# A change to a kernel

A Trainium2 kernel in raw Bass. Each change is traced through the code before it is run; then its result is given, and at the end why.

## The inputs

From the reference program:

~~~python
D_MODEL = 2048
BATCH = 1
SEQ = 256
DEPTH = 1
HG_HEADS = 8
HG_KDIM = 128
HG_VDIM = 128
HG_QF = HG_HEADS * HG_KDIM
HG_WIDTH = HG_HEADS * HG_VDIM
HG_CHUNK = 64
AT_HEADS = 16
AT_KV_HEADS = 2
AT_HEAD_DIM = 64
AT_GROUP = AT_HEADS // AT_KV_HEADS
AT_WIDTH = AT_HEADS * AT_HEAD_DIM
AT_KV_WIDTH = AT_KV_HEADS * AT_HEAD_DIM
WINDOW = 128
BLOCK = 128
D_FF = 4 * D_MODEL
EPS = 1e-6
SPLIT_SIZES = (HG_QF, HG_QF, HG_WIDTH, HG_WIDTH, AT_WIDTH, AT_KV_WIDTH, AT_KV_WIDTH, D_MODEL, D_MODEL)
D_IN = sum(SPLIT_SIZES)
N_DIFF_HEADS = 8
DIFF_QK_DIM = 64
DIFF_V_DIM = 2 * DIFF_QK_DIM
N_DSA_HEADS = 8
DSA_HEAD_DIM = 128
N_IDX_HEADS = 16
IDX_DIM = 64
INDEX_TOPK = 256
D_FF_2 = ((8 * D_MODEL // 3 + 255) // 256) * 256
ROPE_THETA = 500000.0
ROPE_FRACTION = 4
Q_BLOCK = 128
ADA_CHUNKS = 6
RMS_EPS = 1e-6
DIFF_Q = N_DIFF_HEADS * 2 * DIFF_QK_DIM
DIFF_K = N_DIFF_HEADS * 2 * DIFF_QK_DIM
DIFF_V = N_DIFF_HEADS * DIFF_V_DIM
DSA_Q = N_DSA_HEADS * DSA_HEAD_DIM
IDX_K = IDX_DIM
def setup_inputs(seed=0):
    out = dict(first_inputs(seed))
    for name, value in second_inputs(seed + 1).items():
        if name != "x":
            out[name + "_2"] = value
    return out
def setup_inputs(seed=0):
    import zlib
    import numpy as np
    out = dict(_drawn_inputs(seed))
    spreads = {}
    factors = {'q_norm': 3.48,
     'k_norm': 3.366,
     'sinks': 6.792,
     'g_attn_pre_2': 3.259,
     'g_attn_post_2': 4.676,
     'g_ffn_pre_2': 3.479,
     'g_ffn_post_2': 4.841,
     'lambda_q1_2': 64.0,
     'lambda_k1_2': 200.0,
     'lambda_q2_2': 4.103,
     'g_diff_sub_2': 5.543}
    for name, (base, spread) in spreads.items():
        noise = np.random.default_rng([zlib.crc32(name.encode()), seed]).standard_normal(out[name].shape)
        drawn = base * np.exp(spread * noise) if base else spread * noise
        out[name] = __import__('jax').numpy.asarray(drawn.astype(out[name].dtype))
    for name, factor in factors.items():
        out[name] = (out[name] * factor).astype(out[name].dtype)
    return out
~~~

## The kernel

This version passes the check below. Parts that the changes do not touch are left out, as marked.

~~~python
from contextlib import ExitStack
import numpy as np
import concourse.bass as bass
from concourse import mybir
F32 = mybir.dt.float32
F32R = mybir.dt.float32r
I32 = mybir.dt.int32
ACT = mybir.ActivationFunctionType
ALU = mybir.AluOpType
AX = mybir.AxisListType
P = 128
T = 256
# ... lines 13 to 18 left out
SC = 3 * P
QT = (slice(0, P), slice(P, SC))
KEYS = (P, T)
Z_HQ, Z_HF, Z_HI, Z_HG, Z_AQ, Z_AK, Z_AV, Z_AK_RAW, Z_MIX = 0, 8, 16, 24, 32, 40, 42, 43, 32
Z_DQ, Z_DK, Z_DV, Z_SQ, Z_SK, Z_SV, Z_IQ, Z_IKW, Z_IK, Z_FF2 = 0, 8, 16, 24, 32, 33, 34, 42, 43, 32
# ... lines 24 to 29 left out
    def __init__(self, before, steps, wide=None):
# ... lines 31 to 74 left out
def build(nc, x, norm_mix, w_in, lb_logits, hg_norm, q_norm, k_norm, sinks, w_hg_out, w_at_out,
# ... lines 76 to 84 left out
    with ctx:
# ... lines 86 to 176 left out
        tok = at("tok", [P, 2, 2, P], F32, 172)
# ... lines 178 to 196 left out
        ps = ctx.enter_context(nc.psum_tensor("ps", [P, 8, 512], F32))
        sems = {}
        def sem(name):
            if name not in sems:
                sems[name] = ctx.enter_context(nc.semaphore(name))
            return sems[name]
# ... lines 203 to 335 left out
        ropes = ([(Z_IQ + 2 * j, 2, 0) for j in range(4)] + [(Z_SK, 1, 1), (Z_IK, 1, 0)]
# ... lines 337 to 342 left out
        def half(m):
            return slice(64 * (m % 2), 64 * (m % 2) + 64)
# ... lines 345 to 361 left out
        def _(pe):
# ... lines 363 to 396 left out
                        k = 2 * h + kk
                        hi, lo = lhs(k, i * P), lhs(k, T + i * P)
                        w = slice(512 * kk, 512 * kk + 512)
                        nc.tensor.matmul(sums, hi, wh[:, slot, w], start=k == 0, stop=False)
                        nc.tensor.matmul(sums, hi, wl[:, slot, w], start=False, stop=False)
                        mm = nc.tensor.matmul(sums, lo, wh[:, slot, w], start=False, stop=k == 2 * last + 1)
                    if i:
                        mm.then_inc(half_used, 1)
                    elif h == last:
                        mm.then_inc(across_done, 1)
                for h in range(last + 1 - apart):
                    weights(h)
                    tokens(h, 0)
                    tokens(h, 1)
                    if h in after:
                        after[h]()
                for i in range(2):
                    for h in range(last + 1 - apart, last + 1):
                        if i == 0:
                            weights(h)
                        tokens(h, i)
            FULL = [(0, P), (P, P), (2 * P, P), (3 * P, P)]
            def from_hs(n, k):
                return hs[:, k, :]
            def ff_part(k, c0):
                return ff[:, k, c0:c0 + P]
            def factors_across():
                pe.wait_ge(sem("row_diagonal"), 2)
                pe.wait_ge(sem("hs_lo"), ND * FILL_FFN + 12)
                for i in range(2):
                    mm = nc.tensor.matmul(ps[:, bank(LF1.step + 1, 0), i * P:(i + 1) * P], ones[:], turned_r[:, i, :],
                                          start=True, stop=True)
                mm.then_inc(sem("norm_summed"), 1)
            def out_turn(q):
                pe.wait_ge(across_summed, 2 * q + 2)
                for i in range(2):
                    for a in range(2):
                        k = 4 * q + 2 * i + a
                        for t in range(2):
                            mm = nc.tensor.transpose(ps[:, (4, 6, 0, 2)[q] + i, a * T + t * P:a * T + (t + 1) * P],
                                                     x_rows[:, t, k * P:(k + 1) * P], ident[:])
                    mm.then_inc(sem("rows_turned"), 1)
            def rows_turn(f, j, tokens=(0, 1)):
                src, b = (a_rows, f_rows)[f], 4 * f + j % 4
                if j >= 4:
                    pe.wait_ge(sem("hs_value"), ND * f + 2 * (j - 4) + 2)
                for i in tokens:
                    pe.wait_ge(sem("rows_normed"), 8 * f + 4 * i + j // 2 + 1)
                    for a in range(2):
                        mm = nc.tensor.transpose(ps[:, b, a * T + i * P:a * T + (i + 1) * P],
                                                 src[:, i, (2 * j + a) * P:(2 * j + a + 1) * P], ident[:])
                    if i:
                        mm.then_inc(sem("rows_turned"), 1)
            def rows_turns(f):
                rows_turn(f, 0, (0,))
                rows_turn(f, 1, (0,))
                rows_turn(f, 0, (1,))
                rows_turn(f, 1, (1,))
                rows_turn(f, 2)
            def turn_after(f, j):
                return lambda: rows_turn(f, j)
            def pair_sums(ns, b, part=None):
                for n in part or ns:
                    _, kind, row, _ = pair_norms[n]
                    pe.wait_ge(sem("pair_squared"), n + 1)
                    for a in range(2):
                        c = 18 - 2 * (row + a)
                        mm = nc.tensor.matmul(ps[0:20, b, 0:T], sel[:, kind, c:c + 20], psq[:, n % 2, a, :],
                                              start=(n == ns[0] and a == 0), stop=(n == ns[-1] and a == 1))
                    mm.then_inc(sem("pair_summed"), 1)
            def pair_spreads(ns, banks, part=None):
                pe.wait_ge(sem("set_inverted"), PN_SETS.index(ns) + 1)
                for i, n in enumerate(ns):
                    if part is not None and n not in part:
                        continue
                    if i >= len(banks):
                        pe.wait_ge(sem("pair_normed"), n - len(banks) + 1)
                    for a in range(2):
                        c = P * (pair_norms[n][2] + a)
                        mm = nc.tensor.matmul(ps[:, banks[i % len(banks)], a * T:(a + 1) * T],
                                              spread[:, c:c + P], factors[:], start=True, stop=True)
                    mm.then_inc(sem("pair_spread"), 1)
            def first_turn(j):
                pe.wait_ge(sem("x_normed"), 2 * (j // 2) + 2)
                if j >= 4:
                    pe.wait_ge(sem("hs_lo"), 2 * (j - 4) + 2)
                for a in range(2):
                    for t in range(2):
                        mm = nc.tensor.transpose(ps[:, 4 + j % 4, a * T + t * P:a * T + (t + 1) * P],
                                                 xn[:, t, (2 * j + a) * P:(2 * j + a + 1) * P], ident[:])
# ... lines 487 to 498 left out
                first_turn(j)
            step(0, 0, 0, 0, FULL, from_hs, split=(sem("hs_lo"), 0),
                 after=dict([(h, first_turn_after(4 + h)) for h in range(4)] + [(5, vectors_turn)]))
            pe.wait_ge(sem("hs_lo"), ND)
            pe.wait_ge(sem("cols_ready"), 3)
            step(4, 0, 1, 0, FULL, from_hs)
            def normed_part(k, c0):
                return hs[:, k, c0:c0 + P]
            for s in range(2, 4):
                step(4 * s, 0, s, 0, FULL, from_hs)
            for d in range(2):
                pe.wait_ge(tile_summed, 20 + 4 * d)
                across(d, 16 + 4 * d, 4, 4 * d, normed_part)
            for s in range(6, 10):
                if s < 8:
                    pe.wait_ge(sem("v_ready"), 2 * s - 10)
                step(4 * s, 0, s - 2, 0, FULL, from_hs)
            def query_sums():
                pe.wait_ge(tile_summed, 4 * 9 + 4)
                pair_sums(PN_Q, 4)
            step(40, 0, 8, 0, FULL[:2], from_hs, after={3: query_sums})
            def hg_turn(h):
                e = h % 4
                pe.wait_ge(sem("hg_prepared"), 4 * h + 4)
                if h == 0:
                    pe.wait_ge(sem("pair_normed"), 4)
                else:
                    pe.wait_ge(sem("hg_tok"), h)
                    pe.wait_ge(sem("hg_att"), h)
                for i in range(2):
                    mm = nc.tensor.transpose(ps[:, 4, i * P:(i + 1) * P], ed[:, e, i * P:(i + 1) * P], ident[:])
                mm.then_inc(sem("hg_turned"), 1)
                for i in range(2):
                    mm = nc.tensor.matmul(ps[:, 5, i * P:(i + 1) * P], eb[:, e, i * P:(i + 1) * P],
                                          ea[:, e, i * P:(i + 1) * P], start=True, stop=True)
                mm.then_inc(sem("hg_scored"), 1)
            def hg_states(h):
                pe.wait_ge(sem("hg_tok"), h + 1)
                if h:
# ... lines 538 to 548 stand in the diff
            def hg_out(h):
                pe.wait_ge(sem("hg_att"), h + 1)
                pe.wait_ge(sem("hg_state"), 3 * (h + 1))
                if h:
                    pe.wait_ge(sem("hg_out"), h)
                o = ps[:, 7, 0:T]
                for i in range(2):
                    nc.tensor.matmul(o[:, i * P:(i + 1) * P], z[:, Z_HI + h, i * P:(i + 1) * P], att[:, h % 2, i * P:(i + 1) * P],
                                     start=True, stop=False)
                    for c in range(max(1, 2 * i), 2 * i + 2):
                        mm = nc.tensor.matmul(o[:, 64 * c:64 * c + 64], st[:, h % 2, c - 1, :],
                                              ec[:, h % 4, 64 * c:64 * c + 64], start=False, stop=c == 2 * i + 1)
                mm.then_inc(sem("hg_mixed"), 1)
# ... lines 562 to 567 stand in the diff
                mm.then_inc(sem("keys_doubled"), 1)
            def values_turn():
                pe.wait_ge(sem("hg_out"), 8)
                for kt in range(2):
                    mm = nc.tensor.transpose(ps[:, 7, kt * P:(kt + 1) * P], z[:, Z_AV, kt * P:(kt + 1) * P], ident[:])
                mm.then_inc(sem("v_turned"), 1)
            def swa_scores(u):
                g, heads = unit_heads(u)
                pe.wait_ge(sem("pair_normed"), 9)
                if u:
                    pe.wait_ge(SWA["masked"], 2 * u)
                for j, m in enumerate(heads):
                    for qt in range(2):
                        mm = nc.tensor.matmul(ps[:, 4 + j, QT[qt]],
                                              z[half(m), Z_AQ + 2 * g + m // 2, qt * P:(qt + 1) * P],
                                              z[half(m), Z_AK + g // 2, 0:KEYS[qt]], start=True, stop=True)
                    mm.then_inc(SWA["scored"], 1)
            def swa_turn(u):
                pe.wait_ge(SWA["weighted"], 4 * (u + 1))
                if u:
                    pe.wait_ge(sem("swa_out_lo"), u)
                for j in range(2):
                    for i in range(3):
                        mm = nc.tensor.transpose(ps[:, 6 + j, i * P:(i + 1) * P],
                                                 smw1[:, u % 4, j, i * P:(i + 1) * P], ident[:])
                    mm.then_inc(SWA["turned"], 1)
            def swa_mix(u):
                g, heads = unit_heads(u)
                pe.wait_ge(sem("v_ready"), 5)
                pe.wait_ge(SWA["pt_ready"], 2 * (u + 1))
                for j, m in enumerate(heads):
                    dst = ps[half(m), 6, 0:T]
                    v = vt1[:, :, 64 * (g // 2):64 * (g // 2) + 64]
                    w = pt1[:, 2 * (u % 2) + j, :]
                    nc.tensor.matmul(dst[:, 0:P], v[:, 0, :], w[:, 0:P], start=True, stop=True)
                    nc.tensor.matmul(dst[:, P:T], v[:, 0, :], w[:, P:2 * P], start=True, stop=False)
                    mm = nc.tensor.matmul(dst[:, P:T], v[:, 1, :], w[:, 2 * P:3 * P], start=False, stop=True)
                    mm.then_inc(SWA["mixed"], 1)
            def heads_of_first(n):
# ... lines 607 to 672 left out
                if d in (0, 2):
                    pe.wait_ge(sem("hs_lo"), ND * FILL_MIXED + (12, 16)[d // 2])
                across(18 + d, L4.panel + 4 * d, 4, (4, 6, 0, 2)[d], mixed_part,
                       split=(sem("hs_lo"), ND * FILL_MIXED) if d == 0 else None,
                       after={2: out_turn_after(d - 1) if d else mixed_turn_after(3)})
            def ffn_chunk(c):
                t = LF1.step + 4 * c
                for s in range(4):
                    if s < 2:
                        pe.wait_ge(across_summed, 8 * c + 4 + 4 * s)
                    if (c, s) == (0, 0):
                        pe.wait_ge(sem("hs_lo"), ND * FILL_FFN + 8)
                    if (c, s) == (0, 1):
                        pe.wait_ge(sem("rooted"), 1)
                    step(LF1.panel + 4 * s, 32 * c, t + s, 0, FULL, from_hs,
                         split=(sem("hs_lo"), ND * FILL_FFN) if (c, s) == (0, 0) else None,
                         after={1: out_turn_after(3), 4: factors_across} if (c, s) == (0, 0) else {})
                pe.wait_ge(tile_summed, 4 * (t + 4) + 4)
                for d in range(4):
                    if d == 2:
                        pe.wait_ge(tile_summed, 4 * (t + 4) + 8)
                    across(22 + 4 * c + d, LF1.panel + 32 * c + 16 + 4 * d, 4, (4, 6, 0, 2)[d], ff_part,
                           split=(sem("ff_lo"), 16 * c) if d == 0 else None, apart=4 if (c, d) == (3, 3) else 0)
            for c in range(4):
                ffn_chunk(c)
            rows_turns(0)
            def index_prepare():
                pe.wait_ge(tile_summed, 4 * L8B.step + 8)
                nc.tensor.matmul(ps[:, 7, 0:T], dup[0:64, 0, :], z[0:64, Z_IKW, :], start=True, stop=True
                                 ).then_inc(sem("keys_doubled"), 1)
                for kt in range(2):
                    nc.tensor.transpose(ps[:, 6, kt * P:(kt + 1) * P], z[:, Z_SV, kt * P:(kt + 1) * P], ident[:])
                    mm = nc.tensor.transpose(ps[:, 6, 2 * P + 16 * kt:2 * P + 16 * kt + 16],
                                             z[64:80, Z_IKW, kt * P:(kt + 1) * P], ident[64:80, 64:80])
                mm.then_inc(sem("v_turned"), 1)
            def index_scores(i):
                if i == 0:
                    pe.wait_ge(sem("rope_done"), 6)
# ... lines 711 to 722 stand in the diff
                    pe.wait_ge(sem("rope_done"), 10)
                else:
                    pe.wait_ge(DSA["masked"], 2 * u)
                for j in range(2):
                    for qt in range(2):
                        mm = nc.tensor.matmul(ps[:, 4 + j, QT[qt]], z[:, Z_SQ + 2 * u + j, qt * P:(qt + 1) * P],
                                              z[:, Z_SK, 0:KEYS[qt]], start=True, stop=True)
                    mm.then_inc(DSA["scored"], 1)
            def dsa_turn(u):
                pe.wait_ge(DSA["weighted"], 4 * (u + 1))
                if u:
                    pe.wait_ge(DSA["out_hi"], u)
                for j in range(2):
                    for i in range(3):
                        mm = nc.tensor.transpose(ps[:, 6 + j, i * P:(i + 1) * P],
                                                 smw1[:, u % 4, j, i * P:(i + 1) * P], ident[:])
                    mm.then_inc(DSA["turned"], 1)
            def mix(dst, v, w):
                nc.tensor.matmul(dst[:, 0:P], v[:, 0, :], w[:, 0:P], start=True, stop=True)
                nc.tensor.matmul(dst[:, P:T], v[:, 0, :], w[:, P:2 * P], start=True, stop=False)
                return nc.tensor.matmul(dst[:, P:T], v[:, 1, :], w[:, 2 * P:3 * P], start=False, stop=True)
            def dsa_mix(u):
                pe.wait_ge(DSA["pt_ready"], 2 * (u + 1))
                for j in range(2):
                    mix(ps[:, 6, j * T:(j + 1) * T], vts, pt1[:, 2 * (u % 2) + j, :]).then_inc(DSA["mixed"], 1)
            def diff_scores(u):
                pe.wait_ge(sem("rope_done"), 16 if u < 4 else 18)
                if u:
                    pe.wait_ge(DIFF["masked"], 2 * u)
                for j in range(2):
                    for qt in range(2):
                        mm = nc.tensor.matmul(ps[:, 4 + j, QT[qt]], z[half(j), Z_DQ + u, qt * P:(qt + 1) * P],
                                              z[half(j), Z_DK + u, 0:KEYS[qt]], start=True, stop=True)
                    mm.then_inc(DIFF["scored"], 1)
            def diff_turn(u):
                pe.wait_ge(DIFF["weighted"], 4 * (u + 1))
                if u:
                    pe.wait_ge(DIFF["pt_ready"], u)
                else:
                    pe.wait_ge(DSA["out_hi"], 4)
                for i in range(3):
                    mm = nc.tensor.transpose(ps[:, 6, i * P:(i + 1) * P], smw1[:, u % 4, 0, i * P:(i + 1) * P],
                                             ident[:])
                mm.then_inc(DIFF["turned"], 1)
            def diff_mix(u):
                pe.wait_ge(DIFF["pt_ready"], u + 1)
                pe.wait_ge(sem("v_ready"), 9 if u < 4 else 11)
                if u:
                    pe.wait_ge(DIFF["out_hi"], u)
                mix(ps[:, 7, 0:T], vtd[:, :, u, :], pt1[:, u % 2, :]).then_inc(DIFF["mixed"], 1)
# ... lines 773 to 779 stand in the diff
                if n - 6 in DSA_UNITS:
                    dsa_turn(DSA_UNITS[n - 6])
                if n - 7 in DSA_UNITS:
                    dsa_mix(DSA_UNITS[n - 7])
                if n in DIFF_UNITS:
                    diff_scores(DIFF_UNITS[n])
                if n - 6 in DIFF_UNITS:
                    diff_turn(DIFF_UNITS[n - 6])
                if n - 7 in DIFF_UNITS:
                    diff_mix(DIFF_UNITS[n - 7])
                if n == 94:
                    pe.wait_ge(DIFF["masked"], 16)
                    pair_sums(PN_DIFF, 4, part=PN_DIFF[0:2])
                if n == 97:
                    pair_sums(PN_DIFF, 4, part=PN_DIFF[2:3])
                if n == 98:
                    pair_sums(PN_DIFF, 4, part=PN_DIFF[3:4])
                if n == 100:
                    pe.wait_ge(sem("spread_loaded"), 3)
                    pair_spreads(PN_DIFF, (5, 6, 7, 4))
            pe.wait_ge(across_summed, 36)
            step(L7.panel, 0, L7.step, 0, FULL, from_hs, split=(sem("hs_lo"), ND * FILL_A),
                 after={h: turn_after(0, 3 + h) for h in range(5)})
            step(L7.panel + 4, 0, L7.step + 1, 0, FULL, from_hs)
            step(L7.panel + 8, 0, L7.step + 2, 0, FULL[:2] + [(2 * P, 80)], from_hs)
            def narrow_step(i):
                p = L7N.panel + 4 * i
                if i == 0:
                    pe.wait_ge(tile_summed, 4 * L8B.step + 4)
                for h in range(8):
                    slot = (2 * p + h) % WH_SLOTS
                    pe.wait_ge(wl_ready, 2 * p + h + 9)
                    for n, (c0, m) in enumerate(FULL):
                        if h == 0 and i:
                            pe.wait_ge(sem("proj_summed"), 4 * i - 3 + n)
                        for kk in range(2):
                            k = 2 * h + kk
                            w0 = 512 * kk + c0
                            nc.tensor.matmul(ps[:, n, :], wh[:, slot, w0:w0 + m], hs[:, k, :], start=k == 0, stop=False)
# ... lines 819 to 880 left out
        def _(act):
# ... lines 882 to 1098 left out
            def hg_token(h):
                act.wait_ge(sem("hg_turned"), h + 1)
                if h >= 2:
                    act.wait_ge(sem("hg_mixed"), h - 1)
                nc.scalar.activation(tok[:, h % 2, :, :], ps[:, 4, 0:T].rearrange("p (a c) -> p a c", a=2),
# ... lines 1104 to 1106 left out
            def swa_exps(u):
                act.wait_ge(SWA["maxed"], u + 1)
                for j in range(2):
                    for qt in range(2):
                        p = smw1[:, u % 4, j, QT[qt]]
# ... lines 1112 to 1267 left out
            def index_relu(i):
                act.wait_ge(sem("idx_scored"), i + 1)
                if i >= 4:
                    act.wait_ge(sem("idx_added"), 2 * (i - 3))
                nc.scalar.activation(rl[:, i % 4, :], ps[:, 4 + i % 4, 0:SC], ACT.Relu).then_inc(sem("idx_relu"), 1)
            def exps(v, u):
                act.wait_ge(v["maxed"], u + 1)
                for j in range(2):
                    for qt in range(2):
                        p = smw1[:, u % 4, j, QT[qt]]
# ... lines 1278 to 1305 left out
            def heads_of_second(n):
                if n == 25:
                    keys_out(Z_IK, 1, 2, 7)
# ... lines 1309 to 1480 left out
        def _(dve):
# ... lines 1482 to 1551 left out
                    nc.vector.tensor_tensor(hs[:, k, T:2 * T], ts[:, k % 4, :], hs[:, k, 0:T], ALU.subtract
                                            ).then_inc(sem("hs_lo"), 1)
            def row_add(a, p_end, b, dst, src, d, r):
                if r == 0:
                    dve.wait_ge(across_done, a + 1)
                else:
                    dve.wait_ge(half_used, 2 * p_end + 4)
                c = slice(512 * d, 512 * d + 512)
                nc.vector.tensor_tensor(dst[:, r, c], src[:, r, c], ps[:, b + r, :], ALU.add).then_inc(across_summed, 1)
            def rows_add(a, p_end, b, dst, src, d):
                for r in range(2):
                    row_add(a, p_end, b, dst, src, d, r)
            def rows_gain(y, row, d, r, count):
                dve.wait_ge(sem("row_squared"), count)
                c = slice(512 * d, 512 * d + 512)
                nc.vector.tensor_tensor(y[:, r, c], y[:, r, c], row[:, c], ALU.mult).then_inc(sem("row_gained"), 1)
            def rows_reduce(i, squares, tokens=slice(0, 2)):
                dve.wait_ge(sem("row_squared"), squares)
                nc.vector.tensor_reduce(row_sum[i][:, tokens], row_sq[i].rearrange("p (r d) -> p r d", r=2)[:, tokens, :],
                                        AX.X, ALU.add).then_inc(sem("row_reduced"), 1)
            def rows_invert(i, count, tokens=slice(0, 2)):
                dve.wait_ge(sem("row_rooted"), count)
                link(nc.vector.reciprocal(row_root[i][:, tokens], row_root[i][:, tokens]))
            FIRST, OTHERS = slice(0, 1), slice(1, 2)
            FILLS = [(R_A, x_rows, a_rows, a1, mod[:, 0:ND], FILL_A), (R_F, x_back, f_rows, a2, mod[:, 48:48 + ND], FILL_F)]
            def rows_normed(f, q, r):
                i, src, dst, _, _, _ = FILLS[f]
                c = slice(512 * q, 512 * q + 512)
                nc.vector.tensor_scalar(dst[:, r, c], src[:, r, c], row_root[i][:, r:r + 1], None, ALU.mult
                                        ).then_inc(sem("rows_normed"), 1)
            def rows_value(f, j):
                _, _, _, gain, shift, fill = FILLS[f]
                dve.wait_ge(sem("rows_turned"), 8 * f + j + 9)
                for k in (2 * j, 2 * j + 1):
                    if k >= 4:
                        dve.wait_ge(sem("hs_lo"), ND * fill + k - 3)
                    nc.vector.tensor_scalar(ts[:, k % 4, :], ps[:, 4 * f + j % 4, (k % 2) * T:(k % 2 + 1) * T],
                                            gain[:, k:k + 1], shift[:, k:k + 1], ALU.mult, ALU.add
                                            ).then_inc(sem("hs_value"), 1)
            def rows_fill(f, next_half, late=None):
                fill = FILLS[f][5]
                rows_normed(f, 0, 1)
                rows_value(f, 0)
                rows_normed(f, 1, 1)
                hs_low(fill, 0)
                rows_value(f, 1)
                if late is not None:
                    feed(late, 0)
                hs_low(fill, 1)
                rows_value(f, 2)
                feed(next_half, 0)
                hs_low(fill, 2)
                rows_normed(f, 2, 1)
                rows_normed(f, 3, 1)
                feed(next_half + 1, 0)
            def rows_fill_on(f, h):
                if h < 5:
                    rows_value(f, 3 + h)
                    hs_low(FILLS[f][5], 3 + h)
            def pair_invert(ns):
                dve.wait_ge(sem("set_rooted"), PN_SETS.index(ns) + 1)
                link(nc.vector.reciprocal(rstd[0:20, 1, :], rstd[0:20, 1, :]))
                link(nc.vector.tensor_copy(factors[0:20, :], rstd[0:20, 1, :]))
                nc.vector.tensor_tensor(factors[32:52, :], rstd[0:20, 1, :], factors[0:20, :], ALU.subtract
                                        ).then_inc(sem("set_inverted"), 1)
            def pair_scale(ns, banks, part=None):
                for i, n in enumerate(ns):
                    if part is not None and n not in part:
                        continue
                    t0, _, _, gain = pair_norms[n]
                    dve.wait_ge(sem("pair_spread"), n + 1)
                    nc.vector.scalar_tensor_tensor(out=z[:, t0:t0 + 2, :], in0=z[:, t0:t0 + 2, :], scalar=gain,
                                                   in1=ps[:, banks[i % len(banks)], :].rearrange(
                                                       "p (a t) -> p a t", a=2),
                                                   op0=ALU.mult, op1=ALU.mult).then_inc(sem("pair_normed"), 1)
            nc.vector.memset(ones[:], 1.0).then_inc(sem("consts_set"), 1)
            nc.vector.memset(eps, EPS).then_inc(sem("consts_set"), 1)
            nc.vector.memset(half_pi, float(np.pi / 2)).then_inc(sem("consts_set"), 1)
            nc.vector.memset(m8[:, 0, 0:2], 0.0).then_inc(wl_ready, 2 * RAW_SLOTS)
            nc.vector.memset(m8[:, 0, 2:4], 0.0).then_inc(half_used, WH_SLOTS)
            nc.vector.memset(m8[:, 0, 4:6], 0.0).then_inc(tile_summed, 8)
            nc.vector.memset(m8[:, 0, 6:8], 0.0).then_inc(ada_used, 4)
            nc.vector.memset(m8[:, 1, 0:2], 0.0).then_inc(ada_folded, 1)
            dve.wait_ge(sem("x_rooted"), 1)
            link(nc.vector.reciprocal(x_root, x_root))
# ... lines 1637 to 1745 left out
                        total(8, 0, 1, z[:, Z_AV, :], inc=3)
                    feed(8 * s + h + 4, 0)
                    if (s, h) == (6, 3):
                        dve.wait_ge(sem("hg_func"), 1)
                        for j in range(8):
                            f = z[:, Z_HF + j, :]
                            nc.vector.tensor_scalar(f, f, omlb[:, j:j + 1], lbc[:, j:j + 1], ALU.mult, ALU.add
                                                    ).then_inc(sem("hg_forget"), 1)
                    if (s, h) == (7, 2):
                        dve.wait_ge(sem("hg_func"), 3)
                        k8 = z[:, Z_HF:Z_HF + 8, :]
                        nc.vector.tensor_scalar(k8, k8, -1.0, 1.0, ALU.mult, ALU.add).then_inc(sem("hg_key"), 1)
                        dve.wait_ge(sem("masks_loaded"), 48)
                    if s == 7 and h in (3, 4, 5, 6):
                        for j in (2 * h - 6, 2 * h - 5):
                            nc.vector.tensor_tensor_scan(cum[:, j, :], scan1[:], cum[:, j, :], 0.0, ALU.mult, ALU.add
                                                         ).then_inc(sem("hg_cum"), 1)
                    if (s, h) == (7, 7):
                        dve.wait_ge(sem("hg_cum"), 8)
                        hg_shift(0, 4)
                    if (s, h) == (8, 2):
                        nc.vector.memset(att[:], 0.0).then_inc(sem("att_cleared"), 1)
                        hg_decay(0, 4, 4)
                        dve.wait_ge(sem("hg_key"), 1)
                    if s == 8 and h in (3, 4, 5, 6):
                        hg_products(h - 3)
                    if (s, h) == (9, 0):
                        link(nc.vector.memset(factors[:].bitcast(F32), 0.0))
                    if (s, h) == (10, 4):
                        pair_invert(PN_Q)
                if s < 10:
                    for n in range(4):
                        total(s - 2, 0, n, z[:, 4 * s + n, :])
            def hg_mask(h):
                dve.wait_ge(sem("hg_scored"), h + 1)
                if h >= 2:
                    dve.wait_ge(sem("hg_mixed"), h - 1)
                nc.vector.copy_predicated(att[:, h % 2, :], hmask[:], ps[:, 5, 0:T]).then_inc(sem("hg_att"), 1)
# ... lines 1784 to 1790 stand in the diff
                        dve.wait_ge(sem("hg_state"), 3 * h + c)
                        ins = nc.vector.scalar_tensor_tensor(
                            out=st[:, h % 2, c, :], in0=st[:, h % 2, c - 1, :],
                            scalar=dl[:, h % 4, c:c + 1], in1=kv, op0=ALU.mult, op1=ALU.add)
                    ins.then_inc(sem("hg_state"), 1)
            def hg_store(h):
                dve.wait_ge(sem("hg_mixed"), h + 1)
                nc.vector.tensor_copy(z[:, Z_HI + h, :], ps[:, 7, 0:T]).then_inc(sem("hg_out"), 1)
            def swa_mask(u):
                g, heads = unit_heads(u)
                b = u % 4
                if u >= 4:
                    dve.wait_ge(SWA["turned"], 2 * (u - 3))
                for j, m in enumerate(heads):
                    dve.wait_ge(SWA["scored"], 2 * u + j + 1)
                    slope = float(np.float32(2.0) ** np.float32(-8.0 * (4 * g + m + 1) / 16))
                    nc.vector.scalar_tensor_tensor(out=smw1[:, b, j, :], in0=mask[:], scalar=-slope,
                                                   in1=ps[:, 4 + j, 0:SC], op0=ALU.mult, op1=ALU.add
                                                   ).then_inc(SWA["masked"], 1)
                dve.wait_ge(SWA["masked"], 2 * u + 2)
                m3, e3 = (a[:, b, :].rearrange("p (m a) -> p m a", a=2) for a in (mx4, es4))
                for qt in range(2):
                    nc.vector.tensor_reduce(m3[:, :, qt], smw1[:, b, :, QT[qt]], AX.X, ALU.max
                                            ).then_inc(SWA["peaked"], 1)
                dve.wait_ge(SWA["peaked"], 2 * u + 2)
                sk = sink_b[:, 2 * u:2 * u + 2].unsqueeze(2).to_broadcast([P, 2, 2])
                link(nc.vector.tensor_tensor(m3, m3, sk, ALU.max))
                link(nc.vector.tensor_tensor(e3, sk, m3, ALU.subtract))
                nc.vector.tensor_scalar(nmx4[:, b, :], mx4[:, b, :], -1.0, None, ALU.mult).then_inc(SWA["maxed"], 1)
            def swa_weigh(u):
                b = u % 4
                dve.wait_ge(SWA["expd"], 5 * (u + 1))
                link(nc.vector.tensor_tensor(su4[:, b, :], su4[:, b, :], es4[:, b, :], ALU.add))
                link(nc.vector.reciprocal(rs4[:, b, :], su4[:, b, :]))
                for j in range(2):
                    for qt in range(2):
                        p = smw1[:, b, j, QT[qt]]
                        i = 2 * j + qt
# ... lines 1829 to 1971 left out
            for q in range(4):
                rows_normed(0, q, 0)
# ... lines 1974 to 1995 left out
            def index_add(i):
                dve.wait_ge(sem("idx_relu"), i + 1)
                for qt in range(2):
                    if i:
                        dve.wait_ge(sem("idx_added"), 2 * i + qt - 1)
                    nc.vector.scalar_tensor_tensor(out=sc[:, QT[qt]], in0=rl[:, i % 4, QT[qt]],
                                                   scalar=iw[:, qt, i:i + 1], in1=sc[:, QT[qt]],
                                                   op0=ALU.mult, op1=ALU.add).then_inc(sem("idx_added"), 1)
            picked = sem("picked")
            def pick(r):
# ... lines 2006 to 2008 left out
                for find in (True, False):
                    for qt in range(2):
                        if n >= 2:
                            dve.wait_ge(picked, n - 1)
                        if find:
                            ins = nc.vector.max(m8[:, qt, :], sc[:, QT[qt]])
                        else:
                            ins = nc.vector.match_replace(sc[:, QT[qt]], m8[:, qt, :], sc[:, QT[qt]], TAKEN)
# ... lines 2017 to 2023 left out
            def mask_and_max(v, u, scale, add):
# ... lines 2025 to 2031 left out
                for qt in range(2):
                    nc.vector.tensor_reduce(m3[:, :, qt], smw1[:, b, :, QT[qt]], AX.X, ALU.max
# ... lines 2034 to 2036 left out
            def dsa_weigh(u):
# ... lines 2038 to 2040 left out
                for j in range(2):
                    for qt in range(2):
                        p = smw1[:, b, j, QT[qt]]
# ... lines 2044 to 2051 left out
            def diff_weigh(u):
# ... lines 2053 to 2056 left out
                for qt in range(2):
                    p2 = smw1[:, b, 1, QT[qt]]
                    nc.vector.tensor_scalar(p2, p2, rs4[:, b, 2 + qt:3 + qt], None, ALU.mult
                                            ).then_inc(DIFF["weighted"], 1)
                for qt in range(2):
                    p1, p2 = smw1[:, b, 0, QT[qt]], smw1[:, b, 1, QT[qt]]
# ... lines 2063 to 2108 left out
            for s in range(3):
# ... lines 2110 to 2114 left out
                if s < 2:
                    for n in range(4):
                        total(L7.step + s, 0, n, z[:, Z_IQ + 4 * s + n, :])
# ... lines 2118 to 2130 left out
            def mixed_gain(d, r, count):
                rows_gain(mix_rows, ga_row, d, r, count)
            def mixed_into_x(r):
                for d in range(4):
                    c = slice(512 * d, 512 * d + 512)
                    dve.wait_ge(sem("row_gained"), 2 * d + r + 1)
                    nc.vector.scalar_tensor_tensor(out=x_back[:, r, c], in0=mix_rows[:, r, c],
                                                   scalar=row_root[R_MIXED][:, r:r + 1], in1=x_back[:, r, c],
                                                   op0=ALU.mult, op1=ALU.add).then_inc(sem("row_updated"), 1)
            last = 8 * R_MIXED
            for s in range(3):
                p = L8B.panel + 2 * s
                for h in range(4):
                    feed(2 * p + h + 4, 0)
                    if s and h == 2:
                        if s == 1:
                            dve.wait_ge(sem("row_loaded"), 16)
                        for r in range(2):
                            mixed_gain(s - 1, r, last + 2 * s - 1 + r)
                dve.wait_ge(across_copied, 2 * s + 2)
                rows_add(44 + s, p + 2, 2 * s, mix_rows, mix_rows, s)
            for r in range(2):
                mixed_gain(2, r, last + 5 + r)
            dve.wait_ge(across_copied, 8)
            row_add(47, LF2.panel, 6, mix_rows, mix_rows, 3, 0)
            rows_reduce(R_MIXED, last + 7, FIRST)
            mixed_gain(3, 0, last + 7)
            rows_invert(R_MIXED, 4, FIRST)
            dve.wait_ge(sem("xt_reloaded"), 32)
            mixed_into_x(0)
            row_add(47, LF2.panel, 6, mix_rows, mix_rows, 3, 1)
            feed(2 * LF2.panel, 0)
            rows_reduce(R_MIXED, last + 12, OTHERS)
            mixed_gain(3, 1, last + 12)
            rows_invert(R_MIXED, 5, OTHERS)
            rows_reduce(R_F, last + 11, FIRST)
            mixed_into_x(1)
            rows_invert(R_F, 6, FIRST)
            rows_normed(1, 0, 0)
            rows_normed(1, 1, 0)
            rows_reduce(R_F, last + 16, OTHERS)
            rows_normed(1, 2, 0)
            rows_normed(1, 3, 0)
            rows_invert(R_F, 7, OTHERS)
            rows_fill(1, 2 * LF2.panel + 2, late=2 * LF2.panel + 1)
            def gated(p, t, u):
                for h in range(8):
                    feed(2 * p + h + 4, 0)
                    if u[0] + u[1] == 0:
                        rows_fill_on(1, h)
                for n in range(4):
                    total(t, 0, n, ts[:, n, :])
                for n in range(2):
                    dve.wait_ge(sem("silu_ready"), u[0] + u[1] + n + 1)
                    summed(t, 0, 2 + n)
                    nc.vector.tensor_tensor(ts[:, 2 + n, :], ts[:, 2 + n, :], gt[:, n, :], ALU.mult
                                            ).then_inc(sem("ff2_value"), 1)
                for n in range(2):
                    dve.wait_ge(sem("ff2_hi"), u[0] + u[1] + n + 1)
                    nc.vector.tensor_tensor(ff[:, u[1] + n, T:2 * T], ts[:, 2 + n, :], ff[:, u[1] + n, 0:T],
                                            ALU.subtract).then_inc(sem("ff2_lo"), 1)
            for c in range(2):
                for s in range(8):
                    gated(LF2.panel + 48 * c + 4 * s, LF2.step + 8 * c + s, (16 * c, 2 * s))
                for d in range(4):
                    p = LF2.panel + 48 * c + 32 + 4 * d
                    for h in range(8):
                        feed(2 * p + h + 4, 0)
                        if (c, d, h) == (1, 1, 0):
                            dve.wait_ge(ada_read, 12)
                            modulate(gf, 80, C_GFPOST, 0.0)
                            nc.vector.memset(row_sum[R_FF], 0.0).then_inc(sem("gain_ready"), 1)
                    if c:
                        dve.wait_ge(across_copied, 8 + 2 * d + 2)
                        rows_add(52 + d, p + 4, 2 * d, ff_rows, ff_rows, d)
            for s in range(6):
                gated(LF2.panel + 96 + 4 * s, LF2.step + 16 + s, (32, 2 * s))
            def ff_into_x(r):
                for d in range(4):
                    c = slice(512 * d, 512 * d + 512)
                    dve.wait_ge(sem("row_gained"), 8 + 2 * d + r + 1)
                    nc.vector.scalar_tensor_tensor(out=x_back[:, r, c], in0=ff_rows[:, r, c],
                                                   scalar=row_root[R_FF][:, r:r + 1], in1=x_back[:, r, c],
                                                   op0=ALU.mult, op1=ALU.add).then_inc(sem("row_updated"), 1)
# ... lines 2215 to 2237 left out
def constants():
# ... lines 2239 to 2253 left out
    dist = np.concatenate([(qt * P + p)[:, None] - np.arange(KEYS[qt])[None, :] for qt in range(2)], axis=1)
# ... lines 2255 to 2285 left out
~~~

## The check

Each version is built for the chip and then run in the instruction-level simulator with its race detector on. The run must end, and the outputs must be finite and agree with the reference within bounds. A version can fail by a data race, a semaphore race, a deadlock, NaN or inf, wrong values, a read of memory that it has not written, or a refusal by the build. The simulator fills memory that was never written with NaN and refuses most reads of bytes that still belong to an earlier tile.

## Change 1, to the kernel above

~~~diff
--- before.py
+++ after.py
@@ -538,11 +538,10 @@
                     pe.wait_ge(sem("hg_state"), 3 * h)
                 else:
                     pe.wait_ge(sem("v_ready"), 4)
-                for c in (0, 2, 1):
+                for c in (0, 1, 2):
                     r = half(c)
-                    if c == 1:
-                        pe.wait_ge(sem("hg_kv"), 2 * h + 1)
-                    mm = nc.tensor.matmul(ps[:, 6, c * P:(c + 1) * P], tok[r, h % 2, c // 2, :],
+                    mm = nc.tensor.matmul(ps[:, (6, 4)[c % 2], c * P + c % 2 * P:(c + 1) * P + c % 2 * P],
+                                          tok[r, h % 2, c // 2, :],
                                           z[r, Z_HI + h, c // 2 * P:c // 2 * P + P], start=True, stop=True)
                     if c:
                         mm.then_inc(sem("hg_kv"), 1)
@@ -562,6 +561,7 @@
             def keys_double():
                 pe.wait_ge(sem("masks_loaded"), 48)
                 pe.wait_ge(sem("hg_tok"), 8)
+                pe.wait_ge(sem("hg_state"), 24)
                 for h in range(2):
                     mm = nc.tensor.matmul(ps[:, 4, h * T:(h + 1) * T], dup[:, h, :], z[:, Z_AK_RAW, :],
                                           start=True, stop=True)
@@ -711,12 +711,13 @@
                     pe.wait_ge(sem("v_ready"), 7)
                     pe.wait_ge(sem("keys_ready"), 2)
                 if i >= 4:
-                    pe.wait_ge(sem("idx_relu"), i - 3)
-                for qt in range(2):
-                    mm = nc.tensor.matmul(ps[:, 4 + i % 4, QT[qt]],
-                                          z[half(i), Z_IQ + i // 2, qt * P:(qt + 1) * P],
-                                          z[half(i), Z_IK, 0:KEYS[qt]], start=True, stop=True)
-                mm.then_inc(sem("idx_scored"), 1)
+                    pe.wait_ge(sem("idx_relu"), i - 2)
+                for j in (i, i + 1):
+                    for qt in range(2):
+                        mm = nc.tensor.matmul(ps[:, 4 + j % 4, QT[qt]],
+                                              z[half(j), Z_IQ + j // 2, qt * P:(qt + 1) * P],
+                                              z[half(j), Z_IK, 0:KEYS[qt]], start=True, stop=True)
+                    mm.then_inc(sem("idx_scored"), 1)
             def dsa_scores(u):
                 if u == 0:
                     pe.wait_ge(sem("idx_relu"), 16)
@@ -773,7 +774,7 @@
             def heads_of_second(n):
                 if n == 25:
                     index_prepare()
-                if 33 <= n < 49:
+                if n in range(33, 49, 2):
                     index_scores(n - 33)
                 if n in DSA_UNITS:
                     dsa_scores(DSA_UNITS[n])
@@ -1784,7 +1785,7 @@
             def hg_advance(h):
                 dve.wait_ge(sem("hg_kv"), 2 * h + 2)
                 for c in range(3):
-                    kv = ps[:, 6, c * P:(c + 1) * P]
+                    kv = ps[:, (6, 4)[c % 2], c * P + c % 2 * P:(c + 1) * P + c % 2 * P]
                     if c == 0:
                         ins = nc.vector.tensor_copy(st[:, h % 2, 0, :], kv)
                     else:
~~~

### Trace

1. Hunks in order.
- `hg_states`: the order becomes `(0, 1, 2)` and the wait on `hg_kv` before c=1 goes. For c=1 the output moves from bank 6, columns 128:256, to bank 4, columns 256:384.
- `keys_double`: adds `pe.wait_ge(sem("hg_state"), 24)`.
- `index_scores`: one call emits scores i and i+1, and the wait becomes `idx_relu >= i - 2`. Banks are 4 + j%4.
- `heads_of_second`: calls it at n = 33, 35, ..., 47.
- `hg_advance`: `kv` for c=1 is read from bank 4, columns 256:384.

2. Slices for c. The start is `c * P + c % 2 * P`: c=0 gives 0:128 in bank 6; c=1 gives 256:384 in bank 4; c=2 gives 256:384 in bank 6. The reader in `hg_advance` uses the same expression, so the values agree. Every slice is 128 fp32 wide and inside one 512-column bank. VectorE may read one PSUM tensor input, and `in1=kv` is the only one.

3. Is the removed `hg_kv` wait still needed? It held c=1 (rows 64-127 of `tok`) until c=2 (rows 0-63) had finished, since both wrote bank 6. The Trainium skill's PSUM page states that two TensorE writes from different row tiles of one tiling mode into one bank and quadrant collide. Now c=0 and c=2 both use rows 0-63 in bank 6, and c=1 alone uses rows 64-127 in bank 4. No two row tiles of one head share a bank, so the removal holds there.

4. Semaphore counts. c=1 and c=2 each increment `hg_kv`, two per head as before. `hg_advance(h)` waits for `2 * h + 2`: 2 at h=0, 8 at h=3, 16 at h=7. The other printed wait, at 2h+1, is gone. c=0 has no increment, but matmuls complete in program order, so c=2's increment covers it.

5. Accumulation bits in bank 4. The c=1 matmul has `start=True, stop=True`, and the transposes of `hg_turn` do not accumulate. Clearing the bank's bits changes no data in columns 0:256. No partial sum is lost.

6. Who else uses bank 4 while heads run? `hg_turn(h)` writes `ps[:, 4, i * P:(i + 1) * P]`, columns 0:256, on all partitions. `hg_token(h)` on ScalarE reads `ps[:, 4, 0:T]`. New are the PE write of c=1 and the VectorE read of c=1. Columns are disjoint, but the PSUM page says collisions go by bank and quadrant, not by address.

7. Write of c=1 against the ScalarE read. `hg_states(h)` waits for `hg_tok >= h + 1`, so token(h) has finished reading bank 4. Is token(h+1) possibly reading? Only where PE issues `hg_turn(h+1)` before `hg_states(h)`. The call order stands in lines 607 to 672, left out.

8. Read of c=1 against the next PE write. Take h=0. `hg_states(0)` writes bank 4 and raises `hg_kv` to 2. VectorE then runs `hg_advance(0)`: copy for c=0, wait `hg_state >= 1`, then read bank 4 for c=1, raising `hg_state` to 2; c=2 makes it 3. Meanwhile `hg_turn(1)` waits for `hg_prepared >= 8`, `hg_tok >= 1`, `hg_att >= 1`. The first concerns operand preparation, the second is ScalarE's read, the third is `hg_mask(0)`. None names `hg_state`. With mask(0) ahead of advance(0) on the VectorE queue, all three can be met while advance(0) is still to read bank 4.

9. Middle trip, h=4: advance(4) reads bank 4 between `hg_state` 13 and 14. `hg_turn(5)` asks for `hg_prepared >= 24`, `hg_tok >= 5`, `hg_att >= 5`. The same gap remains. Last pair, h=6: turn(7) asks for `hg_tok >= 7` and `hg_att >= 7`, not `hg_state >= 21`.

10. Can another PE wait close it? `hg_out(h)` waits for `hg_state >= 3 * (h + 1)`. Were it always issued before `hg_turn(h+1)`, PE would be held until advance(h) had finished. `hg_states(h+1)` waits for the same value, but it needs token(h+1), hence comes after turn(h+1). So everything rests on where `hg_out(h)` stands, and its call is left out.

11. What do the printed lines say about that order? `tok`, `att` and `st` are indexed by `h % 2`. `hg_token` and `hg_mask` wait, from h=2, for `hg_mixed >= h - 1`, which is out(h-2). Those waits let token(h) and mask(h) run before out(h-1). That overlap is only reachable where turn(h) is issued before out(h-1). If out(h-1) always preceded turn(h), two buffers and those waits would serve nothing. This points to a pipelined order, with turn(h+1) ahead of out(h), but does not prove it.

12. `keys_double` writes bank 4, columns 0:512, overlapping c=1's 256:384. The new wait for 24 = 3·8 covers advance(7). It closes the end of the sequence; turns 1 to 7 have no matching wait.

13. `index_scores` trips. i=0: j=0, 1 in banks 4, 5, behind the waits of i == 0, which include `rope_done >= 6`, all six ropes. i=2: banks 6, 7; `v_ready >= 7` and `keys_ready >= 2` were waited for at i=0. i=4: wait `idx_relu >= 2`, so relu(0) and relu(1) have freed banks 4 and 5. i=14: wait `idx_relu >= 12`, so relu(10) and relu(11) have freed banks 6 and 7. Scores emitted total 16, and `idx_scored` reaches 16.

14. Row tiles in the pair: even j uses rows 0-63 in banks 4 and 6, odd j rows 64-127 in banks 5 and 7. Different tiles are in different banks. `Z_IQ + j // 2` is the same tile for both, with `half(j)` picking the head. The operands are right.

15. Can the stronger wait deadlock? At n=47 relu(11) is needed instead of relu(10). relu(11) needs score 11, issued at n=43, and `idx_added >= 16`, index_add(7). None needs score 14. The ScalarE and VectorE call positions are left out; one step less slack is unlikely to close a cycle.

16. Weighing. The index hunks close on their waits. The `hg` hunks give right values and counts, but put a VectorE read of bank 4 beside the next head's PE transposes into bank 4. The printed waits of `hg_turn` do not order the two, and only an unseen placement of `hg_out(h)` could. The double buffering speaks for an overlapped order. The likeliest first failure is a PSUM bank conflict between `hg_turn(h+1)` and `hg_advance(h)`; a pass remains possible if each head's `hg_out` comes before the next turn.

Verdict before the run: it fails with a data race (chance of passing: 36 in 100).

### Result

The version failed with a data race.

~~~text
PsumBankConflict: PSUM bank conflict (core 0): DVE READ(ps) and the earlier PE WRITE(ps) both use PSUM bank 4, partitions 0-31, and nothing orders them: the earlier instruction is PE instruction #1400 and engine DVE is only synchronized with PE instructions through #1386.
Prior Instruction I-2663 :  PE Matmult out=[dt.float32@ps_set+2176:[[4096, 128], [1, 128]]] in=[dt.float32@ident_79_set:[[128, 128], [1, 128]], dt.float32@ed_103_set+384:[[1024, 128], [1, 128]]] start_tensor_calc=True stop_tensor_calc=True is_transpose=True tile_size=(128, 128) tile_position=(0, 0)  update:S[hg_turned]++1
Current Instruction I-20139 : DVE TensorScalarPtr wait:S[hg_state]>=1 out=[dt.float32@st_109_set+128:[[768, 128], [1, 128]]] in=[dt.float32@st_109_set:[[768, 128], [1, 128]], dt.float32@dl_106_set+1:[[16, 128], [1, 1]], dt.float32@ps_set+2304:[[4096, 128], [1, 128]]] op0=AluOpType.mult reverse0=False op1=AluOpType.add reverse1=False apply_transpose=False is_tensor_scalar_addr=False is_scalar_tensor_tensor=True is_tensor_tensor_scan=False negate_second_output=False  update:S[hg_state]++1
~~~

## Trying a fix

Step 8 found it: `hg_turn(1)`, PE #1400, writes bank 4 at `ps_set+2176`; `hg_advance(0)` reads `ps_set+2304` there, with DVE synchronized only through PE #1386. `hg_turn(h)` needs `hg_state >= 3 * h`; holding it there covers every head.

~~~diff
--- before.py
+++ after.py
@@ -526,4 +526,5 @@
                     pe.wait_ge(sem("hg_tok"), h)
                     pe.wait_ge(sem("hg_att"), h)
+                    pe.wait_ge(sem("hg_state"), 3 * h)
                 for i in range(2):
                     mm = nc.tensor.transpose(ps[:, 4, i * P:(i + 1) * P], ed[:, e, i * P:(i + 1) * P], ident[:])
~~~

At `3 * h`, `hg_advance(h - 1)` has made all its reads, so the transposes follow them. The new risk is deadlock, if that advance needed PE work behind `hg_turn(h)`. The message speaks against it for head 0: before the read, DVE depended on no PE instruction after #1386. Later heads likely keep that order. The wait in `keys_double` and the paired index scores rest on left-out call positions and could hide a second fault. Chance of passing: 82 in 100.

The patched version passed the check.

The pass confirms that the conflict on bank 4 is gone and that the added wait closes no cycle; the patched version was not run on a chip. The patch cures the fault, but "`hg_turn(h)` needs `hg_state >= 3 * h`" is too strong: the c=1 read raises the count to `3 * h - 1`, which is enough. Given up beyond need is the overlap of a turn with the c=2 step of the previous head's advance, which reads bank 6.

## Why change 1 failed

Before the change all three products of a head lay in bank 6, and `hg_states` waits for `hg_state` >= 3h before it writes that bank again. VectorE's state chain never read bank 4, so the waits of `hg_turn` needed no count of it.

The rule is in the Trainium skill's PSUM page: a TensorE write and a VectorE read of one bank and quadrant at once raise `PSUM_COLLISION`, and the reads mostly return wrong data. On a chip the error and the wrong reads come only where the two overlap in time; the failing version was not run on a chip.

The trace in hindsight. The verdict was right, and step 8 decided it.

Two remarks are false. Step 10's "everything rests on where `hg_out(h)` stands", which step 16 repeats with "only", is too strong: `hg_mask(h)` placed behind `hg_advance(h)` on VectorE would also hold the turn, through the wait of `hg_turn(h+1)` on `hg_att`, and step 8 had named that order as a condition. The other is step 13's "all six ropes". Later waits ask for `rope_done` of 10, 16 and 18, so six are not all; the index pairing is unaffected.

Steps 7 and 10 rested on the left-out call order, and step 11 guessed it from the double buffers. The first result settles step 10 for heads 0 and 1: nothing held the turn behind VectorE's read. The patched version settles step 7. Its `hg_turn(h+1)` waits for a count that `hg_advance(h)` reaches only after `hg_states(h)`, so a run that ends has `hg_states(h)` ahead of `hg_turn(h+1)` on PE. Hence `hg_token(h+1)` cannot read bank 4 while c=1 of head h is written.

The index hunks of steps 13 to 15 stand in the patched version, so they passed together with the rest, including the doubt about a deadlock in step 15; no run tested them alone.

To carry over. When a matmul result moves to another PSUM bank, list the accesses to that bank and its quadrants. Check that the new write and the new read are each ordered against every access there by a different engine, reads against reads included, even where the columns are disjoint; the order may come through a chain of waits. A wait added before one later writer does not cover the writers inside the loop.
